# A change to a kernel

A Trainium2 kernel in Tile for eight cores. Each change is traced through the code before it is run; then its result is given, and at the end why.

## The inputs

From the reference program:

~~~python
D_MODEL = 1024
BATCH = 1
SEQ = 512
DEPTH = 2
GRID_W = 64
CTX_LEN = 256
N_HEADS = 16
HEAD_DIM = D_MODEL // N_HEADS
NA_ROWS = 8
NA_COLS = 16
CONV_WIDTH = 3
FFN_HIDDEN = -(-8 * D_MODEL // (3 * 256)) * 256
EPS = 1e-6
NEG_INF = -1e30
kernel_name = "hybrid_conv_natten_prefix_dit"
_drawn_inputs = setup_float32
def setup_float32(seed: int = 0) -> dict:
    key = jax.random.key(0)
    ks = jax.random.split(key, 18)
    D = D_MODEL
    n_conv = (DEPTH + 1) // 2
    n_attn = DEPTH // 2
    def nrm(k, shape):
        return jax.random.normal(k, shape, jnp.float32)
    def lin(k, shape, fan_in, gain=1.0):
        return nrm(k, shape) * (gain * fan_in ** -0.5)
    def norm_gain(k, shape):
        return 1.0 + 0.05 * nrm(k, shape)
    return {
        "x": nrm(ks[0], (BATCH, SEQ, D)),
        "c": nrm(ks[1], (BATCH, D)),
        "ctx": nrm(ks[2], (BATCH, CTX_LEN, D)),
        "c_ctx": nrm(ks[3], (D,)),
        "w_ada": lin(ks[4], (DEPTH, D, 6 * D), D, 0.5),
        "b_ada": 0.02 * nrm(ks[5], (DEPTH, 6 * D)),
        "norm_mix": norm_gain(ks[6], (DEPTH, D)),
        "norm_ffn": norm_gain(ks[7], (DEPTH, D)),
        "conv_w_in": lin(ks[8], (n_conv, D, 3 * D), D),
        "conv_w": lin(ks[9], (n_conv, CONV_WIDTH, D), CONV_WIDTH),
        "conv_w_out": lin(ks[10], (n_conv, D, D), D),
        "attn_w_qkv": lin(ks[11], (n_attn, D, 3 * D), D),
        "attn_q_norm": norm_gain(ks[12], (n_attn, HEAD_DIM)),
        "attn_k_norm": norm_gain(ks[13], (n_attn, HEAD_DIM)),
        "attn_rpb": 0.02 * nrm(ks[14], (n_attn, N_HEADS, 2 * NA_ROWS - 1, 2 * NA_COLS - 1)),
        "attn_w_out": lin(ks[15], (n_attn, D, D), D),
        "ffn_w_in": lin(ks[16], (DEPTH, D, 2 * FFN_HIDDEN), D),
        "ffn_w_out": lin(ks[17], (DEPTH, FFN_HIDDEN, D), FFN_HIDDEN),
    }
def setup_float32(seed=0):
    import zlib
    import numpy as np
    out = dict(_drawn_inputs(seed))
    spreads = {}
    factors = {'ctx': 2.89, 'norm_ffn': 2.809, 'attn_q_norm': 8.0, 'attn_k_norm': 8.0, 'attn_rpb': 200.0}
    for name, (base, spread) in spreads.items():
        noise = np.random.default_rng([zlib.crc32(name.encode()), seed]).standard_normal(out[name].shape)
        drawn = base * np.exp(spread * noise) if base else spread * noise
        out[name] = __import__('jax').numpy.asarray(drawn.astype(out[name].dtype))
    for name, factor in factors.items():
        out[name] = (out[name] * factor).astype(out[name].dtype)
    return out
def setup_inputs():
    return {k: jnp.asarray(v).astype(jnp.bfloat16) for k, v in setup_float32(0).items()}
~~~

## The kernel

This version passes the check below.

~~~python
from concourse import mybir
import concourse.bass as bass
from concourse.masks import make_identity
AF = mybir.ActivationFunctionType
ALU = mybir.AluOpType
AX = mybir.AxisListType
BF = mybir.dt.bfloat16
F32 = mybir.dt.float32
ALL = ("core_a", "core_b", "hbm")
GROUPS = [list(range(8))]
EPS = 1e-6
NEG = -1e30
D = 1024
HID = 2816
HS = HID // 8
def input_shard_spec():
    return {
        "c": (None, ALL),
        "c_ctx": (ALL,),
        "w_ada": (None, ALL, None),
        "conv_w": (None, None, ALL),
        "conv_w_out": (None, None, ALL),
        "attn_rpb": (None, ALL, None, None),
        "attn_w_out": (None, None, ALL),
        "ffn_w_out": (None, ALL, None),
    }
def kernel(tc, ins, outs):
    nc = tc.nc
    out = outs[0]
    from contextlib import ExitStack
    with ExitStack() as es:
        sb = es.enter_context(tc.sbuf_pool(name="sb", bufs=1))
        wk = es.enter_context(tc.sbuf_pool(name="wk", bufs=2))
        pp = es.enter_context(tc.psum_pool(name="pp", bufs=6))
        pa = es.enter_context(tc.psum_pool(name="pa", bufs=2))
        def big():
            return pp.tile([128, 512], F32, name="mm")
        def aux(dt=F32):
            return pa.tile([128, 512 if dt == F32 else 1024], dt, name="aux" if dt == F32 else "auxb", tag="aux")
        def pers(shape, dt, name, tag=None):
            return sb.tile(shape, dt, name=name, tag=tag or name)
        ET = mybir.EngineType
        es.enter_context(tc.manual_schedule(engines={ET.PE, ET.Activation, ET.DVE, ET.Pool, ET.SP}))
        pid_v = nc.vector.partition_id()
        pid_a = nc.scalar.partition_id()
        CH = ["A", "B", "C"]
        PW = 262
        modr0 = pers([128, 8, 32], F32, "modr0")
        modr1 = pers([128, 8, 6], F32, "modr1")
        modr2 = pers([128, 8, 14], F32, "modr2")
        zall = {c: pers([128, 8, 256], BF, "zall" + c) for c in CH}
        h1all = {c: pers([128, 8, PW], BF, "h1all" + c) for c in CH}
        rs0 = {c: pers([128, 8, 256], BF, "rs0" + c) for c in CH}
        h2all = {c: pers([128, 8, PW], BF, "h2all" + c) for c in CH}
        xall = {c: h2all[c][:].rearrange("p r f -> p (r f)")[:, 0:2048].rearrange("p (r k c) -> p r k c", r=8, k=8) for c in CH}
        oall = {"B": zall["A"], "C": zall["B"]}
        h3all = {"B": h1all["A"], "C": h1all["B"]}
        rs1 = {"B": rs0["A"], "C": rs0["B"]}
        fin = {"B": zall["C"], "C": rs0["C"]}
        recvs = [modr0, modr1, modr2] +  [d[c] for d in (zall, h1all, rs0, h2all) for c in CH] + \
                []
        cc = es.enter_context(tc.collective(replica_groups=GROUPS, shared_outs=[t[:] for t in recvs], sems=len(recvs) + 11))
        semi = [0]
        def send(dst, src, **kw):
            s = cc.sems[semi[0]]
            semi[0] += 1
            inc = cc.remote_dma_broadcast_einops(dst, src, remote_sem=s, **kw)
            cc.wait_inc(s, inc, acquire=[dst])
        AG = "R p f -> S p R f"
        A2A = "R p S f -> S p R f"
        SYNC = mybir.DependencyInfo(mybir.DependencyClass.Sync, mybir.DependencyReason.DATA)
        gate_on = [None]
        def gate(ins):
            gate_on[0] = ins
        def load(dst, src):
            i = nc.sync.dma_start(out=dst, in_=src)
            if gate_on[0] is not None:
                tc.add_manual_dep(i.ins, gate_on[0].ins.name, SYNC, reason="dma pacing")
                gate_on[0] = None
            return i
        cT = pers([128, 2], BF, "cT")
        wada = [pers([128, 6144], BF, "wada0", tag="wada")]
        prow = pers([128, 128], BF, "prow")
        prow2 = pers([35, 128], BF, "prow2")
        xtok = pers([96, 1024], BF, "xtok")
        wci = pers([128, 8, 3, 128], BF, "wci")
        xown = pers([128, 6, 128], BF, "xown")
        wco = pers([128, 8, 128], BF, "wco")
        nc.gpsimd.dma_start(out=cT[:, 0:1], in_=ins["c"].rearrange("b k -> k b"))
        nc.gpsimd.dma_start(out=cT[:, 1:2], in_=ins["c_ctx"].rearrange("(k b) -> k b", b=1))
        nc.scalar.preload_act_table_set("natural_log_exp_and_others")
        nc.scalar.dma_start(out=xtok[0:32, :], in_=ins["ctx"][0, bass.ds(pid_a * 32, 32), :])
        nc.scalar.dma_start(out=xtok[32:96, :], in_=ins["x"][0, bass.ds(pid_a * 64, 64), :])
        nc.scalar.dma_start(out=prow[0:96, :], in_=ins["b_ada"].rearrange("l (b c) -> (l b) c", c=128))
        nc.scalar.dma_start(out=prow[96:112, :], in_=ins["norm_mix"].rearrange("l (b c) -> (l b) c", c=128))
        nc.scalar.dma_start(out=prow[112:128, :], in_=ins["norm_ffn"].rearrange("l (b c) -> (l b) c", c=128))
        nc.vector.memset(prow2[:], 0.0)
        def load_wada(l, qs):
            for q in qs:
                load(wada[l][:, 1024 * q:1024 * q + 1024], ins["w_ada"][l, :, 1024 * q:1024 * q + 1024])
        def load_wco(q):
            load(wco[:, 4 * q:4 * q + 4], ins["conv_w_out"][0, 512 * q:512 * q + 512].rearrange("(k p) c -> p k c", p=128))
        def load_wci(j):
            for q in range(2):
                load(wci[:, 4 * q:4 * q + 4, j, :],
                     ins["conv_w_in"][0, 512 * q:512 * q + 512, bass.ds(pid_sp * 128 + j * 1024, 128)].rearrange("(k p) c -> p k c", p=128))
        load_wada(0, (0,))
        pid_sp = nc.sync.partition_id()
        load_wada(0, (1,))
        load_wci(2)
        load_wci(1)
        load(prow2[32:35, :], ins["conv_w"][0])
        load(prow2[0:30, 0:31], ins["attn_rpb"].rearrange("l h a b -> (l h a) b"))
        for i, nm in enumerate(("attn_q_norm", "attn_k_norm")):
            load(prow2[30 + i:31 + i, :].rearrange("o (h d) -> o h d", h=2), ins[nm][:, :].unsqueeze(1).to_broadcast([1, 2, 64]))
        wfi = []
        wfo = []
        def load_wfi(l, qs):
            if len(wfi) <= l:
                wfi.append(pers([128, 8, 2, HS], BF, "wfi%d" % l, tag="wfi"))
            for q in qs:
                for g in range(2):
                    load(wfi[l][:, 2 * q:2 * q + 2, g, :],
                         ins["ffn_w_in"][l, 256 * q:256 * q + 256, bass.ds(pid_sp * HS + g * HID, HS)].rearrange("(k p) c -> p k c", p=128))
        def load_wfo(l):
            wo = pers([128, 3, D], BF, "wfo%d" % l, tag="wfo")
            for k in range(2):
                load(wo[:, k, :], ins["ffn_w_out"][l, 128 * k:128 * k + 128, :])
            load(wo[0:96, 2, :], ins["ffn_w_out"][l, 256:352, :])
            wfo.append(wo)
        ident = pers([128, 128], BF, "ident")
        make_identity(nc, ident[:])
        identf = pers([128, 128], F32, "identf")
        ones = pers([128, 128], BF, "ones")
        nc.vector.memset(ones[:], 1.0)
        epst = pers([128, 1], F32, "epst")
        nc.vector.memset(epst[:], EPS)
        mhalf = pers([128, 4], F32, "mhalf")
        nc.vector.memset(mhalf[:], -0.5)
        bd = pers([128, 128], BF, "bd")
        sc = pers([128, 2], BF, "silc")
        ce = pers([128, 2], F32, "ce")
        nc.scalar.activation(ce[:], cT[:], AF.Exp, scale=-1.0)
        ce2 = pers([128, 2], F32, "ce2")
        nc.vector.tensor_scalar_add(ce2[:], ce[:], 1.0)
        nc.vector.reciprocal(ce2[:], ce2[:])
        nc.vector.tensor_mul(sc[:], cT[:], ce2[:])
        def ada(l, blocks):
            ps = aux()
            for i, b in enumerate(blocks):
                nc.tensor.matmul(ps[:, 2 * i:2 * i + 2], wada[l][:, 128 * b:128 * b + 128], sc[:], start=True, stop=True)
            return ps
        ss = pers([96, 2], F32, "ss")
        jk1 = wk.tile([96, 512], BF, name="jk1", bufs=1)
        jk2 = wk.tile([96, 512], BF, name="jk2", bufs=1)
        nc.scalar.activation(jk1[:], xtok[:, 0:512], AF.Square, accum_out=ss[:, 0:1])
        nc.vector.scalar_tensor_tensor(out=jk2[:], in0=xtok[:, 512:1024], scalar=1.0, in1=xtok[:, 512:1024], op0=ALU.mult, op1=ALU.mult, accum_out=ss[:, 1:2])
        sst = pers([96, 1], F32, "sst")
        nc.vector.tensor_add(sst[:], ss[:, 0:1], ss[:, 1:2])
        lnt = pers([96, 1], F32, "lnt")
        nc.scalar.activation(lnt[:], sst[:], AF.Ln, bias=epst[0:96, :], scale=1.0 / D)
        rst = pers([96, 1], F32, "rst")
        nc.scalar.activation(rst[:], lnt[:], AF.Exp, scale=-0.5)
        ps = ada(0, range(16))
        mp0 = pers([128, 32], F32, "mp0")
        nc.vector.tensor_copy(mp0[:], ps[:, 0:32])
        send(modr0[:], mp0[:], repeat=AG)
        dgx = pers([96, 96], BF, "dgx")
        nc.vector.tensor_scalar_mul(dgx[:], ident[0:96, 0:96], rst[:])
        ptx = [big() for _ in range(2)]
        for k in range(8):
            nc.tensor.matmul(ptx[k // 4][:, 96 * (k % 4):96 * (k % 4) + 96], xtok[:, 128 * k:128 * k + 128], dgx[:], start=True, stop=True)
        xs = pers([128, 3, 8, 32], BF, "xs")
        ptv = [p_[:, 0:384].rearrange("p (k c) -> p k c", c=96) for p_ in ptx]
        nc.vector.tensor_copy(xs[:, 0, 0:4, :], ptv[0][:, :, 0:32])
        gate(nc.scalar.copy(xs[:, 0, 4:8, :], ptv[1][:, :, 0:32]))
        load_wci(0)
        def send_x(t):
            send(xall[CH[t]].rearrange("p r k c -> p r (k c)"), xs[:, t].rearrange("p k c -> p (k c)"), repeat=AG)
        send_x(0)
        psb = aux(BF)
        nc.tensor.transpose(psb[:, 0:128], prow[:], ident[:])
        PB = pers([128, 128], F32, "PB")
        nc.vector.tensor_copy(PB[:], psb[:, 0:128])
        def warm(n):
            w_ = aux()
            for _ in range(n):
                nc.tensor.matmul(w_[:], ones[:], wada[0][:, 0:512], start=True, stop=True)
        warm(5)
        mod0 = pers([128, 16, 2], F32, "mod0")
        nc.vector.tensor_reduce(out=mod0[:].rearrange("p b c -> p (b c)"), in_=modr0[:].rearrange("p r f -> p f r"), axis=AX.X, op=ALU.add)
        nc.vector.tensor_add(mod0[:], mod0[:], PB[:, 0:16].unsqueeze(2).to_broadcast([128, 16, 2]))
        sA = pers([128, 8, 2], F32, "sA")
        nc.vector.scalar_tensor_tensor(out=sA[:], in0=mod0[:, 8:16, :], scalar=1.0, in1=PB[:, 96:104].unsqueeze(2).to_broadcast([128, 8, 2]), op0=ALU.add, op1=ALU.mult)
        for k in range(8):
            src = ptv[k // 4][:, k % 4, 32:96].rearrange("p (t c) -> p t c", c=32)
            if k < 4:
                nc.vector.tensor_scalar(out=xs[:, 1:3, k, :], in0=src, scalar1=sA[:, k, 0:1], scalar2=mod0[:, k, 0:1], op0=ALU.mult, op1=ALU.add)
            else:
                gx = nc.scalar.activation(xs[:, 1:3, k, :], src, AF.Identity, bias=mod0[:, k, 0:1], scale=sA[:, k, 0:1])
        gate(gx)
        load_wada(0, (2, 3, 4))
        load(xown[:, 0:2, :], ins["ctx"][0, :, bass.ds(pid_sp * 128, 128)].rearrange("(t p) c -> p t c", p=128))
        load_wco(0)
        send_x(1)
        send_x(2)
        xa = xall["A"]
        for k in range(8):
            if k % 3 == 2:
                nc.scalar.activation(xa[:, :, k, :], xa[:, :, k, :], AF.Identity, bias=mod0[:, k, 1:2], scale=sA[:, k, 1:2])
            else:
                nc.vector.tensor_scalar(out=xa[:, :, k, :], in0=xa[:, :, k, :], scalar1=sA[:, k, 1:2], scalar2=mod0[:, k, 1:2], op0=ALU.mult, op1=ALU.add)
        J = pers([31, 55], BF, "J")
        nc.gpsimd.memset(J[:], 0.0)
        nc.gpsimd.affine_select(out=J[:], in_=J[:], pattern=[[1, 55]], compare_op=ALU.not_equal, fill=1.0, base=-46, channel_multiplier=1)
        M16 = pers([16, 4, 16], F32, "M16")
        M8 = pers([16, 2, 8], F32, "M8")
        nc.gpsimd.memset(M16[:], 0.0)
        nc.gpsimd.memset(M8[:], 0.0)
        def keep_ge(ap, n, step, base, cm):
            nc.gpsimd.affine_select(out=ap, in_=ap, pattern=[[step, n]], compare_op=ALU.is_ge, fill=NEG, base=base, channel_multiplier=cm)
        keep_ge(M8[:, 0, :], 8, 1, 8, -1)
        keep_ge(M16[:, 0, 8:16], 8, -1, -9, 1)
        keep_ge(M16[:, 1, :], 16, 1, 0, -1)
        keep_ge(M16[:, 2, :], 16, -1, -1, 1)
        keep_ge(M16[:, 3, 0:8], 8, 1, 0, -1)
        keep_ge(M8[:, 1, :], 8, -1, -1, 1)
        def tok_rc(ap):
            return ap.rearrange("p (r c) -> p r c", c=32)
        def tok_cr(ap):
            return ap.rearrange("p (c r) -> p r c", r=8)
        zt = {"A": pers([128, 258], F32, "ztA"), "X": pers([128, 514], F32, "ztX")}
        nc.vector.memset(zt["A"][:, 0:1], 0.0)
        nc.vector.memset(zt["A"][:, 257:258], 0.0)
        nc.vector.memset(zt["X"][:, 0:1], 0.0)
        nc.vector.memset(zt["X"][:, 513:514], 0.0)
        def zview(ch, s):
            if ch == "A":
                return zt["A"][:, s:s + 256].rearrange("p (r c) -> p r c", c=32)
            o = 32 if ch == "C" else 0
            return zt["X"][:, s:s + 512].rearrange("p (r c) -> p r c", c=64)[:, :, o:o + 32]
        def conv_mm(ch, j):
            p_ = big()
            for k in range(8):
                nc.tensor.matmul(p_[:, 0:256], wci[:, k, j, :], xall[ch][:, :, k, :], start=(k == 0), stop=(k == 7))
            return p_
        def conv_cu(ch):
            pu = conv_mm(ch, 2)
            u = wk.tile([128, 256], F32, name="u")
            nc.scalar.copy(u[:], pu[:, 0:256])
            pc = conv_mm(ch, 1)
            nc.vector.tensor_mul(zview(ch, 1), tok_rc(pc[:, 0:256]), tok_rc(u[:]))
        def conv_b(ch):
            a = wk.tile([128, 256], F32, name="za")
            nc.scalar.mul(tok_rc(a[:]), zview(ch, 1), cw[:, 1:2])
            a2 = wk.tile([128, 256], F32, name="za2")
            nc.vector.scalar_tensor_tensor(out=tok_rc(a2[:]), in0=zview(ch, 0), scalar=cw[:, 0:1], in1=tok_rc(a[:]), op0=ALU.mult, op1=ALU.add)
            a3 = wk.tile([128, 256], F32, name="za3")
            nc.vector.scalar_tensor_tensor(out=tok_rc(a3[:]), in0=zview(ch, 2), scalar=cw[:, 2:3], in1=tok_rc(a2[:]), op0=ALU.mult, op1=ALU.add)
            pb = conv_mm(ch, 0)
            zs = pers([128, 256], BF, "zs" + ch)
            o_ = zs[:].rearrange("p (r c) -> p r c", c=32) if ch == "A" else tok_cr(zs[:])
            gate(nc.vector.tensor_mul(o_, tok_rc(pb[:, 0:256]), tok_rc(a3[:])))
            if ch == "A":
                load_wco(1)
                load_wfi(0, (0,))
            elif ch == "B":
                load(xown[:, 2:6, :], ins["x"][0, :, bass.ds(pid_sp * 128, 128)].rearrange("(t p) c -> p t c", p=128))
            gate_on[0] = None
            send(zall[ch][:], zs[:], repeat=AG)
        def norm_a(x1, s_ap, sh_ap, nm):
            pay = pers([128, PW], BF, "pay" + nm)
            sq = wk.tile([128, 256], BF, name="sq")
            nc.scalar.activation(sq[:], x1, AF.Square)
            nc.vector.tensor_scalar_mul(pay[:, 0:256], x1, s_ap)
            nc.vector.tensor_copy(pay[:, 256:257], sh_ap)
            nc.vector.memset(pay[:, 257:258], 0.0)
            return pay, sq
        def norm_b(ps_, dst, after=None):
            pay, sq = ps_
            ps = aux()
            for t in range(2):
                nc.tensor.matmul(ps[:, t:t + 1], sq[:, 128 * t:128 * t + 128], ones[:, 0:1], start=True, stop=True)
            nc.vector.tensor_copy(pay[:, 258:260], ps[:, 0:2])
            g_ = nc.vector.tensor_sub(pay[:, 260:262], ps[:, 0:2], pay[:, 258:260])
            send(dst[:], pay[:], repeat=AG)
            if after:
                gate(g_)
                after()
        def rn_a(all_):
            ms = wk.tile([128, 2], F32, name="ms")
            nc.vector.tensor_reduce(out=ms[:], in_=all_[:, :, 258:262].rearrange("p r (l t) -> p t r l", l=2), axis=AX.XY, op=ALU.add)
            ms2 = wk.tile([128, 2], F32, name="ms2")
            nc.vector.tensor_scalar(out=ms2[:], in0=ms[:], scalar1=1.0 / D, scalar2=EPS, op0=ALU.mult, op1=ALU.add)
            r_ = wk.tile([128, 2], F32, name="r_")
            nc.gpsimd.tensor_tensor(out=r_[:], in0=ms2[:], in1=mhalf[:, 0:2], op=ALU.pow)
            return r_
        def rn_d(r_):
            dd = wk.tile([128, 256], BF, name="dd")
            for t in range(2):
                nc.vector.tensor_scalar_mul(dd[:, 128 * t:128 * t + 128], ident[:], r_[:, t:t + 1])
            return dd
        def rn_b(dd):
            ps = aux()
            nc.tensor.matmul(ps[:, 0:256], ones[:], dd[:], start=True, stop=True)
            rb = wk.tile([128, 256], F32, name="rb")
            nc.scalar.copy(rb[:], ps[:, 0:256])
            return rb
        def own_mod(recv, l, j0, nj):
            m = pers([128, nj, 2], F32, "om%d_%d" % (l, j0))
            nc.vector.tensor_reduce(out=m[:].rearrange("p b c -> p (b c)"), in_=recv[:].rearrange("p r f -> p f r"), axis=AX.X, op=ALU.add)
            n_ = min(nj, 6)
            nc.vector.tensor_add(m[:, 0:n_], m[:, 0:n_], PBo[:, 6 * l + j0:6 * l + j0 + n_].unsqueeze(2).to_broadcast([128, n_, 2]))
            if nj > 6:
                nc.vector.tensor_add(m[:, 6:7], m[:, 6:7], PBo[:, 5:6].unsqueeze(2).to_broadcast([128, 1, 2]))
            return m
        def scaled(m_ap, g_ap, nm):
            s = pers([128, 2], F32, nm)
            nc.vector.scalar_tensor_tensor(out=s[:], in0=m_ap, scalar=1.0, in1=g_ap.to_broadcast([128, 2]), op0=ALU.add, op1=ALU.mult)
            return s
        ada_ps = {}
        def ada_mm(srcs, i0, nm):
            if nm not in ada_ps:
                ada_ps[nm] = aux()
            for i, (w_, b) in enumerate(srcs):
                nc.tensor.matmul(ada_ps[nm][:, 2 * (i0 + i):2 * (i0 + i) + 2], w_[:, 128 * b:128 * b + 128], sc[:], start=True, stop=True)
        def ada_fin(nj, dst, nm):
            mp = pers([128, 8, nj, 2], F32, "mpo" + nm)
            g_ = nc.vector.tensor_copy(mp[:], ada_ps[nm][:, 0:16 * nj].rearrange("p (j s c) -> p s j c", j=nj, s=8))
            send(dst[:], mp[:].rearrange("p s j c -> p s (j c)"), rearrange=A2A)
            return g_
        conv_cu("A")
        psb = aux(BF)
        nc.tensor.transpose(psb[:, 0:35], prow2[:], ident[0:35, 0:35])
        PC = pers([128, 35], F32, "PC")
        nc.vector.tensor_copy(PC[:], psb[:, 0:35])
        cw = PC[:, 32:35]
        conv_b("A")
        conv_cu("B")
        conv_cu("C")
        ada_mm([(wada[0], b) for b in range(16, 40)], 0, "0")
        gate(ada_fin(3, modr1, "0"))
        load_wfi(0, (1,))
        PBo = pers([128, 16], F32, "PBo")
        nc.vector.tensor_copy(PBo[:], PB[:].rearrange("p (g r) -> p g r", r=8)[:, :, bass.ds(pid_v, 1)].rearrange("p g o -> p (g o)"))
        conv_b("B")
        conv_b("C")
        xT = {c: pers([128, 256], F32, "xT" + c) for c in CH}
        pt = aux(BF)
        for t in range(2):
            nc.tensor.transpose(pt[:, 128 * t:128 * t + 128], xown[:, t, :], ident[:])
        nc.scalar.copy(xT["A"][:], pt[:, 0:256])
        def residual_x():
            pt = aux(BF)
            for t in range(4):
                nc.tensor.transpose(pt[:, 128 * t:128 * t + 128], xown[:, 2 + t, :], ident[:])
            for i, ch in enumerate("BC"):
                nc.scalar.copy(tok_cr(xT[ch][:]), pt[:, 0:512].rearrange("p (r c) -> p r c", c=64)[:, :, 32 * i:32 * i + 32])
        om0 = own_mod(modr1, 0, 2, 3)
        w5 = pers([128, 1024], BF, "w5")
        s2_0 = scaled(om0[:, 2, :], PBo[:, 14:15], "s2_0")
        x1 = {}
        def conv_out(ch):
            who = 1 if ch == "A" else 0
            ps = big()
            for k in range(8):
                nc.tensor.matmul(ps[:, 0:256], wco[:, k, :], zall[ch][:, k, :], start=(k == 0), stop=(k == 7))
            x1[ch] = pers([128, 256], F32, "x1" + ch)
            nc.vector.scalar_tensor_tensor(out=x1[ch][:], in0=ps[:, 0:256], scalar=om0[:, 0, who:who + 1], in1=xT[ch][:], op0=ALU.mult, op1=ALU.add)
            return norm_a(x1[ch][:], s2_0[:, who:who + 1], om0[:, 1, who:who + 1], "1" + ch)
        Rb = pers([31, 30], BF, "Rb")
        gG = pers([128, 1], F32, "gG")
        U = pers([16, 40, 30], BF, "U")
        TB = pers([16, 15, 2, 80], BF, "TB")
        SEG = {}
        tb_ops = []
        def u_mm(g):
            d0, nd = ((0, 16), (16, 16), (32, 8))[g]
            pu = aux()
            for i in range(nd):
                d = d0 + i - 8
                s0 = 31 - d
                nc.tensor.matmul(pu[0:16, 30 * i:30 * i + 30], J[:, s0:s0 + 16], Rb[:], start=True, stop=True)
            nc.scalar.copy(U[:, d0:d0 + nd, :].rearrange("p d f -> p (d f)"), pu[0:16, 0:30 * nd])
        o = 0
        for (seg, d, w, M) in ((("0", 0), 0, 8, M8[:, 0, :]), (("0", 1), 8, 16, M16[:, 0, :]), (("i", 0), -8, 16, M16[:, 1, :]),
                               (("i", 1), 8, 16, M16[:, 2, :]), (("3", 0), -8, 16, M16[:, 3, :]), (("3", 1), 8, 8, M8[:, 1, :])):
            SEG[seg] = (o, w)
            for h in range(2):
                tb_ops.append((d, w, M, h, o))
            o += w
        def tb(n):
            for _ in range(n):
                d, w, M, h, o = tb_ops.pop(0)
                uin = U[:, d + 8:d + 8 + w, :].rearrange("p w (h a) -> p h a w", h=2)
                nc.gpsimd.tensor_tensor(out=TB[:, :, h, o:o + w], in0=uin[:, h], in1=M.unsqueeze(1).to_broadcast([16, 15, w]), op=ALU.add)
        wada.append(pers([128, 6144], BF, "wada1", tag="wada"))
        def load_w1a():
            load(w5[:], ins["w_ada"][0, :, 5120:6144])
            load_wada(1, range(6))
        nA = conv_out("A")
        nc.scalar.copy(Rb[:], PC[0:31, 0:30])
        u_mm(0)
        norm_b(nA, h1all["A"], lambda: (load_wfi(0, (2, 3)), load_wfo(0)))
        residual_x()
        u_mm(1)
        nB = conv_out("B")
        u_mm(2)
        nc.vector.memset(bd[:], 0.0)
        nc.vector.memset(bd[0:64, 0:64], 1.0)
        nc.vector.memset(bd[64:128, 64:128], 1.0)
        nc.vector.tensor_copy(identf[:], ident[:])
        nc.vector.scalar_tensor_tensor(out=gG[:], in0=PC[:, 30:31], scalar=0.125, in1=PC[:, 31:32], op0=ALU.mult, op1=ALU.mult)
        norm_b(nB, h1all["B"], lambda: load_w1a())
        nC = conv_out("C")
        nc.scalar.preload_act_table_set("silu_and_others")
        wqkv = pers([128, 8, 3, 128], BF, "wqkv", tag="wqkv")
        wao = pers([128, 8, 128], BF, "wao", tag="wao")
        def load_wqkv():
            for j in (1, 2, 0):
                for q in range(2):
                    load(wqkv[:, 4 * q:4 * q + 4, j, :],
                         ins["attn_w_qkv"][0, 512 * q:512 * q + 512, bass.ds(pid_sp * 128 + j * 1024, 128)].rearrange("(k p) c -> p k c", p=128))
        def load_wao():
            for q in range(2):
                load(wao[:, 4 * q:4 * q + 4], ins["attn_w_out"][0, 512 * q:512 * q + 512].rearrange("(k p) c -> p k c", p=128))
        KT = ((0, 128), (128, 128), (256, 96))
        def ffn(l, all_, dst, hooks, rb=None, late=False):
            def hook(n):
                for f in hooks.get(n, ()):
                    f()
            hid = wk.tile([128, 3, 256], BF, name="hid", bufs=2)
            if rb is None:
                r_ = rn_a(all_)
            else:
                rb = rb()
            for m, (o, n) in enumerate(KT):
                pg, pu = big(), big()
                for ks in ((range(4), range(4, 6), range(6, 8)) if late and m == 0 else (range(8),)):
                    for p_, g in ((pg, 0), (pu, 1)):
                        for k in ks:
                            nc.tensor.matmul(p_[0:n, 0:257], wfi[l][:, k, g, o:o + n], all_[:, k, 0:257], start=(k == 0), stop=(k == 7))
                if rb is None:
                    rb = rn_b(rn_d(r_))
                bg = wk.tile([128, 2], F32, name="bg", bufs=4)
                nc.vector.tensor_copy(bg[0:n, 0:1], pg[0:n, 256:257])
                tg = wk.tile([128, 256], F32, name="tg")
                nc.vector.tensor_mul(tg[0:n, :], pg[0:n, 0:256], rb[0:n, :])
                sg = wk.tile([128, 256], F32, name="sg")
                nc.scalar.activation(sg[0:n, :], tg[0:n, :], AF.Silu, bias=bg[0:n, 0:1])
                nc.vector.tensor_copy(bg[0:n, 1:2], pu[0:n, 256:257])
                tu = wk.tile([128, 256], F32, name="tu")
                nc.vector.tensor_mul(tu[0:n, :], pu[0:n, 0:256], rb[0:n, :])
                nc.vector.scalar_tensor_tensor(out=hid[0:n, m, :], in0=tu[0:n, :], scalar=bg[0:n, 1:2], in1=sg[0:n, :], op0=ALU.add, op1=ALU.mult)
                hook("m%d" % m)
            part = wk.tile([128, 8, 256], BF, name="part", bufs=2)
            pso = {}
            def o_mm(mp, mm, ks):
                if mp not in pso:
                    pso[mp] = big()
                m = 2 * mp + mm
                for k in ks:
                    n = KT[k][1]
                    nc.tensor.matmul(pso[mp][:, 256 * mm:256 * mm + 256], wfo[l][0:n, k, 128 * m:128 * m + 128], hid[0:n, k, :], start=(k == 0), stop=(k == 2))
            def o_ev(mp):
                eng = nc.scalar.copy if mp % 2 == 0 else nc.vector.tensor_copy
                return eng(part[:, 2 * mp:2 * mp + 2, :].rearrange("p a f -> p (a f)"), pso[mp][:])
            for mp in range(4):
                o_mm(mp, 0, (0, 1))
            for mp in range(4):
                o_mm(mp, 0, (2,))
                o_mm(mp, 1, (0, 1, 2))
                g_ = o_ev(mp)
                hook("o%d" % mp)
            send(dst[:], part[:], rearrange=A2A)
            gate(g_)
            hook("end")
            gate_on[0] = None
        def ffn_sum(rs, g_ap, xin, xout):
            ps = big()
            for r in range(8):
                nc.tensor.matmul(ps[:, 0:256], ident[:], rs[:, r, :], start=(r == 0), stop=(r == 7))
            nc.vector.scalar_tensor_tensor(out=xout, in0=ps[:, 0:256], scalar=g_ap, in1=xin, op0=ALU.mult, op1=ALU.add)
        x2 = {c: pers([128, 256], F32, "x2" + c) for c in CH}
        m1 = {}
        nrm = {}
        def sum2_a(ch):
            who = 1 if ch == "A" else 0
            ffn_sum(rs0[ch], m1["om"][:, 6, who:who + 1], x1[ch][:], x2[ch][:])
            nrm["2" + ch] = norm_a(x2[ch][:], m1["s1"][:, who:who + 1], m1["om"][:, 0, who:who + 1], "2" + ch)
        def sum2_b(ch):
            norm_b(nrm["2" + ch], h2all[ch], load_ffn1 if ch == "C" else None)
        def load_ffn1():
            load_wfi(1, range(4))
            load_wfo(1)
        def mods1():
            om = m1["om"] = own_mod(modr2, 1, 0, 7)
            m1["s1"] = scaled(om[:, 1, :], PBo[:, 13:14], "s1_1")
            m1["s2"] = scaled(om[:, 4, :], PBo[:, 15:16], "s2_1")
        rn = {}
        def pre_a(nm, all_):
            return lambda: rn.__setitem__(nm, rn_a(all_))
        def pre_d(nm):
            return lambda: rn.__setitem__(nm, rn_d(rn[nm]))
        def pre_b(nm):
            return lambda: rn.__setitem__(nm, rn_b(rn[nm]))
        a1 = [(wada[1], b) for b in range(48)] + [(w5, b) for b in range(8)]
        a1o = list(range(56))
        def ada1(lo, hi):
            return lambda: ada_mm(a1[lo:hi], lo, "1")
        ffn(0, h1all["A"], rs0["A"], {"m0": [lambda: norm_b(nC, h1all["C"]), lambda: tb(2)],
                                      "m1": [pre_a("1B", h1all["B"]), lambda: tb(2)],
                                      "m2": [pre_d("1B"), ada1(48, 56), ada1(0, 8), pre_b("1B")],
                                      "o0": [ada1(8, 24)], "o1": [ada1(24, 40), lambda: tb(2)], "o2": [ada1(40, 48)], "o3": [lambda: ada_fin(7, modr2, "1")], "end": [load_wqkv]}, late=True)
        ffn(0, h1all["B"], rs0["B"], {"m0": [lambda: tb(2), pre_a("1C", h1all["C"])], "m1": [mods1, lambda: sum2_a("A"), lambda: tb(2)],
                                      "m2": [pre_d("1C"), lambda: sum2_b("A"), pre_b("1C"), lambda: tb(2)], "end": [load_wao]}, rb=lambda: rn["1B"])
        Bias = pers([128, 8, 2, 80], BF, "Bias")
        for r in range(8):
            nc.sync.dma_start(out=Bias[16 * r:16 * r + 16, :, :, :], in_=TB[:, 7 - r:15 - r, :, :])
        ffn(0, h1all["C"], rs0["C"], {"m0": [pre_a("A", h2all["A"])], "m1": [lambda: sum2_a("B"), pre_d("A")], "m2": [lambda: sum2_b("B"), pre_b("A")]}, rb=lambda: rn["1C"])
        nc.scalar.preload_act_table_set("natural_log_exp_and_others")
        qn = pers([128, 512], BF, "qn")
        kn = pers([128, 512], BF, "kn")
        knc = pers([128, 256], BF, "knc")
        vT = pers([128, 512], BF, "vT")
        vTc = pers([128, 256], BF, "vTc")
        OFF = {"A": 0, "B": 0, "C": 256}
        pj = {}
        rbs = {}
        tt = {}
        sqq = {}
        def q_mm(ch, j):
            ps = pj[j] = big()
            for k in range(8):
                nc.tensor.matmul(ps[:, 0:257], wqkv[:, k, j, :], h2all[ch][:, k, 0:257], start=(k == 0), stop=(k == 7))
        def q_t(ch, j):
            ps = pj[j]
            rb = rbs[ch]
            bq = wk.tile([128, 1], F32, name="bq", bufs=6)
            nc.vector.tensor_copy(bq[:], ps[:, 256:257])
            t = wk.tile([128, 256], F32, name="qt", bufs=4)
            nc.vector.tensor_mul(t[:], ps[:, 0:256], rb[:])
            if j == 2:
                dst = vTc[:] if ch == "A" else vT[:, OFF[ch]:OFF[ch] + 256]
                nc.vector.tensor_scalar_add(dst, t[:], bq[:])
                return
            sq = wk.tile([128, 256], BF, name="sqq", bufs=3)
            nc.scalar.activation(sq[:], t[:], AF.Square, bias=bq[:])
            tt[j] = (t, bq, sq)
            if j == 0:
                tt["q2"] = wk.tile([128, 256], F32, name="qt2", bufs=1)
                nc.vector.tensor_scalar(out=tt["q2"][:], in0=t[:], scalar1=bq[:], scalar2=gG[:, 0:1], op0=ALU.add, op1=ALU.mult)
        rqs = {}
        def q_n1(ch, j):
            p2 = aux()
            nc.tensor.matmul(p2[:, 0:256], bd[:], tt[j][2][:], start=True, stop=True)
            ln = wk.tile([128, 256], F32, name="ln")
            nc.scalar.activation(ln[:], p2[:, 0:256], AF.Ln, bias=epst[:], scale=1.0 / 64)
            rq = rqs[j] = wk.tile([128, 256], F32, name="rq")
            nc.scalar.activation(rq[:], ln[:], AF.Exp, scale=-0.5)
        def q_n2(ch, j):
            off = OFF[ch]
            t, bq, _ = tt[j]
            r_ = rqs[j]
            if j == 1:
                dst = knc[:] if ch == "A" else kn[:, off:off + 256]
                nc.vector.scalar_tensor_tensor(out=dst, in0=t[:], scalar=bq[:], in1=r_[:], op0=ALU.add, op1=ALU.mult)
            else:
                nc.vector.tensor_mul(qn[:, off:off + 256].rearrange("p (j r c) -> p j r c", j=2, r=8),
                                     tt["q2"][:].rearrange("p (j c r) -> p j r c", j=2, r=8), r_[:].rearrange("p (j c r) -> p j r c", j=2, r=8))
        V = pers([128, 7, 128], BF, "V")
        BLK = ((0, 64), (64, 128), (192, 128), (320, 128), (448, 64))
        def v_blk(bs):
            pt = aux(BF)
            for i, b in enumerate(bs):
                o, n = BLK[b] if b < 5 else (128 * (b - 5), 128)
                nc.tensor.transpose(pt[0:n, 128 * i:128 * i + 128], (vT if b < 5 else vTc)[:, o:o + n], ident[:])
            for i, b in enumerate(bs):
                n = BLK[b][1] if b < 5 else 128
                nc.vector.tensor_copy(V[0:n, b, :], pt[0:n, 128 * i:128 * i + 128])
        opay = {c: pers([128, 256], BF, "opay" + c) for c in "BC"}
        st = {}
        def att_s(j, h):
            hs = slice(64 * h, 64 * h + 64)
            ps = big()
            off = 0
            offs = []
            lq = qn[hs, 128 * j:128 * j + 128]
            nc.tensor.matmul(ps[:, 0:256], lq, knc[hs, :], start=True, stop=True)
            offs = [(0, 128, 5), (128, 128, 6)]
            off = 256
            for bi in ((1, 0) if j == 0 else (0, 1)):
                b = j + bi
                c0, n = BLK[b]
                so, sw = SEG[("0ii3"[j], bi)]
                nc.tensor.matmul(ps[:, off:off + n], lq, kn[hs, c0:c0 + n], start=True, stop=False)
                nc.tensor.matmul(ps[:, off:off + n], ident[:], Bias[:, :, h, so:so + sw].rearrange("p r w -> p w r"), start=False, stop=True)
                offs.append((off, n, b))
                off += n
            nm = wk.tile([128, 1], F32, name="nm", bufs=4)
            nc.vector.tensor_reduce(out=nm[:], in_=ps[:, 0:off], axis=AX.X, op=ALU.max, negate=True)
            st[j, h] = (ps, nm, offs, off)
        def att_e(j, h):
            ps, nm, offs, nt = st[j, h]
            P = wk.tile([128, 512], BF, name="P", bufs=4)
            sm = wk.tile([128, 1], F32, name="sm", bufs=4)
            nc.scalar.activation(P[:, 0:nt], ps[:, 0:nt], AF.Exp, bias=nm[:], accum_out=sm[:])
            st[j, h] = (P, sm, offs)
        def att_t(j, h, eng=0):
            P, sm, offs = st[j, h]
            pT = pp.tile([128, 1024], BF, name="pT", tag="mm")
            for i, (o, n, b) in enumerate(offs):
                nc.tensor.transpose(pT[0:n, 128 * i:128 * i + 128], P[:, o:o + n], ident[:])
            PT = wk.tile([128, 512], BF, name="PT", bufs=3)
            cp = nc.vector.tensor_copy if eng else nc.scalar.copy
            if offs[3][1] == 128:
                cp(PT[:], pT[:, 0:512])
            else:
                cp(PT[:, 0:384], pT[:, 0:384])
                cp(PT[0:64, 384:512], pT[0:64, 384:512])
            st[j, h] = (PT, sm, offs)
        po = {}
        def att_o(j, h):
            hs = slice(64 * h, 64 * h + 64)
            PT, sm, offs = st[j, h]
            if h == 0:
                po[j] = (big(), wk.tile([128, 128], BF, name="ob"))
            pq, ob = po[j]
            for i, (o, n, b) in enumerate(offs):
                nc.tensor.matmul(pq[:, hs], PT[0:n, 128 * i:128 * i + 128], V[0:n, b, hs], start=(i == 0), stop=(i == 3))
            rc = wk.tile([128, 1], F32, name="rc", bufs=4)
            nc.vector.reciprocal(rc[:], sm[:])
            nc.vector.tensor_scalar_mul(ob[:, hs], pq[:, hs], rc[:])
        def att_f(j):
            ob = po[j][1]
            pf = aux(BF)
            nc.tensor.transpose(pf[:, 0:128], ob[:], ident[:])
            c = "BC"[j // 2]
            nc.vector.tensor_copy(opay[c][:, 128 * (j % 2):128 * (j % 2) + 128].rearrange("p (c r) -> p r c", r=8),
                                  pf[:, 0:128].rearrange("p (r c) -> p r c", c=16))
            if j % 2 == 1:
                send(oall[c][:], opay[c][:], repeat=AG)
        rbs["A"] = rn["A"]
        q_mm("A", 1)
        q_mm("A", 2)
        q_t("A", 1)
        pre_a("B", h2all["B"])()
        q_t("A", 2)
        q_mm("B", 1)
        q_n1("A", 1)
        pre_d("B")()
        q_mm("B", 0)
        rbs["B"] = rn_b(rn["B"])
        q_n2("A", 1)
        q_t("B", 1)
        sum2_a("C")
        q_t("B", 0)
        q_mm("B", 2)
        q_n1("B", 1)
        sum2_b("C")
        q_n1("B", 0)
        q_t("B", 2)
        q_n2("B", 1)
        q_n2("B", 0)
        v_blk((5, 6))
        v_blk((0, 1))
        att_s(0, 0)
        att_s(0, 1)
        att_e(0, 0)
        att_e(0, 1)
        pre_a("C", h2all["C"])()
        q_mm("C", 1)
        att_t(0, 0)
        pre_d("C")()
        q_mm("C", 2)
        rbs["C"] = rn_b(rn["C"])
        att_t(0, 1)
        q_t("C", 1)
        att_o(0, 0)
        q_n1("C", 1)
        q_t("C", 2)
        q_mm("C", 0)
        att_o(0, 1)
        att_f(0)
        q_n2("C", 1)
        v_blk((2, 3, 4))
        x3 = {}
        def attn_out(c):
            ps = big()
            for k in range(8):
                nc.tensor.matmul(ps[:, 0:256], wao[:, k, :], oall[c][:, k, :], start=(k == 0), stop=(k == 7))
            x3[c] = pers([128, 256], F32, "x3" + c)
            nc.vector.scalar_tensor_tensor(out=x3[c][:], in0=ps[:, 0:256], scalar=m1["om"][:, 2, 0:1], in1=x2[c][:], op0=ALU.mult, op1=ALU.add)
            nrm["3" + c] = norm_a(x3[c][:], m1["s2"][:, 0:1], m1["om"][:, 3, 0:1], "3" + c)
        order = [(j, h) for j in range(1, 4) for h in range(2)]
        n_it = len(order)
        att_s(*order[0])
        att_s(*order[1])
        att_e(*order[0])
        q_t("C", 0)
        att_e(*order[1])
        q_n1("C", 0)
        q_n2("C", 0)
        for i in range(n_it + 1):
            if i + 2 < n_it:
                att_s(*order[i + 2])
            if i < n_it:
                att_t(*order[i], eng=(i % 3 == 2))
            if i + 2 < n_it:
                att_e(*order[i + 2])
            if i == 5:
                attn_out("B")
            if i >= 1:
                att_o(*order[i - 1])
                if order[i - 1][1] == 1:
                    att_f(order[i - 1][0])
        norm_b(nrm["3B"], h3all["B"])
        nc.scalar.preload_act_table_set("silu_and_others")
        x4 = {c: pers([128, 256], F32, "x4" + c) for c in "BC"}
        og = out[0].rearrange("(r c) d -> c r d", c=64)
        def fin_a(c):
            ffn_sum(rs1[c], m1["om"][:, 5, 0:1], x3[c][:], x4[c][:])
        def fin_b(c):
            i = "BC".index(c)
            pt = aux()
            for t in range(2):
                nc.tensor.transpose(pt[:, 128 * t:128 * t + 128], x4[c][:, 128 * t:128 * t + 128], identf[:])
            fp = pers([128, 2, 128], BF, "fp" + c)
            nc.vector.tensor_copy(fp[:].rearrange("p t f -> p (t f)"), pt[:, 0:256])
            fv = fin[c][:].rearrange("p r f -> p (r f)").rearrange("p (t r f) -> p t r f", t=2, r=8)
            send(fv, fp[:], repeat="R p t f -> S p t R f")
            for t in range(2):
                for hf in range(2):
                    eng = nc.sync if t == 0 or c == "B" else nc.scalar
                    eng.dma_start(out=og[32 * i + 16 * t + 8 * hf:32 * i + 16 * t + 8 * hf + 8], in_=fv[64 * hf:64 * hf + 64, t].rearrange("p r f -> p (r f)"))
        ffn(1, h3all["B"], rs1["B"], {"m1": [lambda: attn_out("C")], "m2": [lambda: norm_b(nrm["3C"], h3all["C"])], "o2": [pre_a("3C", h3all["C"])], "o3": [pre_d("3C"), pre_b("3C")]})
        ffn(1, h3all["C"], rs1["C"], rb=lambda: rn["3C"], hooks={"m1": [lambda: fin_a("B")], "m2": [lambda: fin_b("B")]})
        fin_a("C")
        fin_b("C")
~~~

## The check

Each version is built for the chip and then run in the instruction-level simulator with its race detector on. The run must end, and the outputs must be finite and agree with the reference within bounds. A version can fail by a data race, a semaphore race, a deadlock, NaN or inf, wrong values, a read of memory that it has not written, or a refusal by the build. The simulator fills memory that was never written with NaN and refuses most reads of bytes that still belong to an earlier tile. Tile gives a tile its slot at its first write; tiles of one tag take their slots in the order in which the code first writes them, while other ready work may be reordered; a deadlock over slots is found when the kernel is built.

## Change 1, to the kernel above

~~~diff
--- before.py
+++ after.py
@@ -337,13 +337,16 @@
         cw = PC[:, 32:35]
         conv_b("A")
         conv_cu("B")
-        conv_cu("C")
         ada_mm([(wada[0], b) for b in range(16, 40)], 0, "0")
         gate(ada_fin(3, modr1, "0"))
         load_wfi(0, (1,))
+        conv_cu("C")
         PBo = pers([128, 16], F32, "PBo")
         nc.vector.tensor_copy(PBo[:], PB[:].rearrange("p (g r) -> p g r", r=8)[:, :, bass.ds(pid_v, 1)].rearrange("p g o -> p (g o)"))
         conv_b("B")
+        om0 = own_mod(modr1, 0, 2, 3)
+        w5 = pers([128, 1024], BF, "w5")
+        s2_0 = scaled(om0[:, 2, :], PBo[:, 14:15], "s2_0")
         conv_b("C")
         xT = {c: pers([128, 256], F32, "xT" + c) for c in CH}
         pt = aux(BF)
@@ -356,9 +359,6 @@
                 nc.tensor.transpose(pt[:, 128 * t:128 * t + 128], xown[:, 2 + t, :], ident[:])
             for i, ch in enumerate("BC"):
                 nc.scalar.copy(tok_cr(xT[ch][:]), pt[:, 0:512].rearrange("p (r c) -> p r c", c=64)[:, :, 32 * i:32 * i + 32])
-        om0 = own_mod(modr1, 0, 2, 3)
-        w5 = pers([128, 1024], BF, "w5")
-        s2_0 = scaled(om0[:, 2, :], PBo[:, 14:15], "s2_0")
         x1 = {}
         def conv_out(ch):
             who = 1 if ch == "A" else 0
@@ -376,7 +376,7 @@
         tb_ops = []
         def u_mm(g):
             d0, nd = ((0, 16), (16, 16), (32, 8))[g]
-            pu = aux()
+            pu = big()
             for i in range(nd):
                 d = d0 + i - 8
                 s0 = 31 - d
@@ -398,21 +398,22 @@
         def load_w1a():
             load(w5[:], ins["w_ada"][0, :, 5120:6144])
             load_wada(1, range(6))
+        nc.scalar.copy(Rb[:], PC[0:31, 0:30])
         nA = conv_out("A")
-        nc.scalar.copy(Rb[:], PC[0:31, 0:30])
         u_mm(0)
+        u_mm(1)
+        residual_x()
         norm_b(nA, h1all["A"], lambda: (load_wfi(0, (2, 3)), load_wfo(0)))
-        residual_x()
-        u_mm(1)
+        u_mm(2)
+        warm(2)
         nB = conv_out("B")
-        u_mm(2)
         nc.vector.memset(bd[:], 0.0)
         nc.vector.memset(bd[0:64, 0:64], 1.0)
         nc.vector.memset(bd[64:128, 64:128], 1.0)
         nc.vector.tensor_copy(identf[:], ident[:])
         nc.vector.scalar_tensor_tensor(out=gG[:], in0=PC[:, 30:31], scalar=0.125, in1=PC[:, 31:32], op0=ALU.mult, op1=ALU.mult)
+        nC = conv_out("C")
         norm_b(nB, h1all["B"], lambda: load_w1a())
-        nC = conv_out("C")
         nc.scalar.preload_act_table_set("silu_and_others")
         wqkv = pers([128, 8, 3, 128], BF, "wqkv", tag="wqkv")
         wao = pers([128, 8, 128], BF, "wao", tag="wao")
@@ -508,12 +509,12 @@
         a1o = list(range(56))
         def ada1(lo, hi):
             return lambda: ada_mm(a1[lo:hi], lo, "1")
-        ffn(0, h1all["A"], rs0["A"], {"m0": [lambda: norm_b(nC, h1all["C"]), lambda: tb(2)],
-                                      "m1": [pre_a("1B", h1all["B"]), lambda: tb(2)],
-                                      "m2": [pre_d("1B"), ada1(48, 56), ada1(0, 8), pre_b("1B")],
+        ffn(0, h1all["A"], rs0["A"], {"m0": [lambda: norm_b(nC, h1all["C"]), pre_a("1B", h1all["B"]), lambda: tb(2)],
+                                      "m1": [pre_d("1B"), lambda: tb(2)],
+                                      "m2": [pre_b("1B"), ada1(48, 56), ada1(0, 8)],
                                       "o0": [ada1(8, 24)], "o1": [ada1(24, 40), lambda: tb(2)], "o2": [ada1(40, 48)], "o3": [lambda: ada_fin(7, modr2, "1")], "end": [load_wqkv]}, late=True)
-        ffn(0, h1all["B"], rs0["B"], {"m0": [lambda: tb(2), pre_a("1C", h1all["C"])], "m1": [mods1, lambda: sum2_a("A"), lambda: tb(2)],
-                                      "m2": [pre_d("1C"), lambda: sum2_b("A"), pre_b("1C"), lambda: tb(2)], "end": [load_wao]}, rb=lambda: rn["1B"])
+        ffn(0, h1all["B"], rs0["B"], {"m0": [lambda: tb(2), pre_a("1C", h1all["C"])], "m1": [pre_d("1C"), mods1, lambda: sum2_a("A"), lambda: tb(2)],
+                                      "m2": [pre_b("1C"), lambda: sum2_b("A"), lambda: tb(2)], "end": [load_wao]}, rb=lambda: rn["1B"])
         Bias = pers([128, 8, 2, 80], BF, "Bias")
         for r in range(8):
             nc.sync.dma_start(out=Bias[16 * r:16 * r + 16, :, :, :], in_=TB[:, 7 - r:15 - r, :, :])
@@ -658,32 +659,37 @@
         q_mm("B", 2)
         q_n1("B", 1)
         sum2_b("C")
+        warm(4)
         q_n1("B", 0)
         q_t("B", 2)
+        v_blk((5, 6))
+        warm(2)
         q_n2("B", 1)
         q_n2("B", 0)
-        v_blk((5, 6))
         v_blk((0, 1))
         att_s(0, 0)
         att_s(0, 1)
         att_e(0, 0)
         att_e(0, 1)
         pre_a("C", h2all["C"])()
+        warm(2)
         q_mm("C", 1)
         att_t(0, 0)
         pre_d("C")()
+        rbs["C"] = rn_b(rn["C"])
         q_mm("C", 2)
-        rbs["C"] = rn_b(rn["C"])
+        q_t("C", 1)
         att_t(0, 1)
-        q_t("C", 1)
+        q_n1("C", 1)
         att_o(0, 0)
-        q_n1("C", 1)
+        q_mm("C", 0)
         q_t("C", 2)
-        q_mm("C", 0)
+        q_n2("C", 1)
+        q_t("C", 0)
         att_o(0, 1)
+        q_n1("C", 0)
+        v_blk((2, 3, 4))
         att_f(0)
-        q_n2("C", 1)
-        v_blk((2, 3, 4))
         x3 = {}
         def attn_out(c):
             ps = big()
@@ -695,13 +701,11 @@
         order = [(j, h) for j in range(1, 4) for h in range(2)]
         n_it = len(order)
         att_s(*order[0])
+        att_e(*order[0])
+        q_n2("C", 0)
         att_s(*order[1])
-        att_e(*order[0])
-        q_t("C", 0)
         att_e(*order[1])
-        q_n1("C", 0)
-        q_n2("C", 0)
-        for i in range(n_it + 1):
+        for i in range(n_it + 2):
             if i + 2 < n_it:
                 att_s(*order[i + 2])
             if i < n_it:
@@ -710,11 +714,13 @@
                 att_e(*order[i + 2])
             if i == 5:
                 attn_out("B")
-            if i >= 1:
+            if 1 <= i <= n_it:
                 att_o(*order[i - 1])
-                if order[i - 1][1] == 1:
-                    att_f(order[i - 1][0])
-        norm_b(nrm["3B"], h3all["B"])
+            if i == n_it:
+                norm_b(nrm["3B"], h3all["B"])
+            if i in (3, 5, 7):
+                att_f(order[i - 2][0])
+        warm(10)
         nc.scalar.preload_act_table_set("silu_and_others")
         x4 = {c: pers([128, 256], F32, "x4" + c) for c in "BC"}
         og = out[0].rearrange("(r c) d -> c r d", c=64)
~~~

### Trace

1. The diff, hunk by hunk.
 - Hunk 1: `conv_cu("C")` goes after the mod exchange; `om0`, `w5`, `s2_0` go before `conv_b("C")`. Touches tag "mm", `zt["X"]`, `modr1`.
 - Hunk 2: the old place of `om0`, `w5`, `s2_0` is emptied.
 - Hunk 3: `u_mm` takes its PSUM tile from `big()` (tag "mm") and not `aux()`.
 - Hunk 4: `Rb` copied earlier; `u_mm`, `residual_x`, `norm_b`, `conv_out` reordered; `warm(2)` added, reading `wada[0]` and `ones` into an aux tile.
 - Hunk 5: `pre_a`, `pre_d`, `pre_b` hooks of the first two ffn calls come earlier.
 - Hunk 6: `warm(4)`, `warm(2)`, `warm(2)` in the attention lead-in; the q and v steps are reordered.
 - Hunk 7: `att_e`, `att_s`, `q_n2` reordered.
 - Hunk 8: the loop runs to `n_it + 2`, with `norm_b(nrm["3B"])` and `att_f` by index; `warm(10)` after it.

2. Hunk 1. Does `conv_b("B")` read the C half of `zt["X"]` before it is written? `conv_cu("C")` still precedes `PBo` and both `conv_b` calls, so both halves are written first. `om0` reads `modr1`, whose send with `acquire=[dst]` is inside `ada_fin(3, modr1, "0")`, earlier in the text. `PBo` is copied before `conv_b("B")`. `w5` is only named there; its first write remains in `load_w1a`. The hunk closes.

3. Hunk 3. A tile of `big()` is [128, 512] F32, one bank. `u_mm` uses 30 * 16 = 480 columns, so it fits. Around hunk 4 the "mm" tiles live at once are those of `conv_out` and `u_mm`, each evacuated by the next `scalar_tensor_tensor` or `scalar.copy` in its own function, so fewer than six are held. `Rb` is copied from `PC[0:31, 0:30]` before `u_mm(0)`, and `PC` was evacuated before `conv_b("A")`.

4. Hunk 4, tag "sq" with two buffers. `norm_a` writes sq for A, B and C in that order. A's is read in `norm_b(nA)` before `conv_out("B")`. With `conv_out("C")` now ahead of `norm_b(nB)`, B and C are live together: two tiles in two slots. That holds. `residual_x` fills `xT["B"]` and `xT["C"]` before `conv_out("B")` and `conv_out("C")` read them.

5. The `warm` helper. Its line is `nc.tensor.matmul(w_[:], ones[:], wada[0][:, 0:512], start=True, stop=True)`. It names `wada[0]`, the tile called "wada0", made with `tag="wada"` in pool `sb`, which has `bufs=1`. The second tile, `wada.append(pers([128, 6144], BF, "wada1", tag="wada"))`, shares that single slot of 12288 bytes per partition. Its first write is the DMA in `load_wada(1, range(6))`, called from `load_w1a`, passed to `norm_b(nB, ...)`. The question is on which side of this write each `warm` call lies.
 - `warm(5)`, old: far before it.
 - `warm(2)` of hunk 4: before `nB = conv_out("B")`, and so before `norm_b(nB, ...)`. It reads wada0 while wada0 holds the slot, with the bytes loaded by `load_wada(0, (0,))`. This call closes.
 - `warm(4)`, `warm(2)`, `warm(2)` of hunk 6 and `warm(10)` of hunk 8: all after `sum2_b("C")`, long after both ffn(0) calls on A and B. They still name `wada[0]`.

6. What follows for the slot. A tile's release depends on all its accessors, and wada1 can take its one slot only after wada0's release. wada0's last accessor is now the tenth matmul of `warm(10)`, after the attention loop. So the first `load` of `load_wada(1, ...)` on the sync queue must wait for that matmul on the tensor engine.

7. Can the tensor engine reach `warm(4)` without wada1? `tc.manual_schedule(engines={ET.PE, ...})` keeps PE in text order. In ffn(0, A), hook "m2" runs `ada1(48, 56)`, then `ada1(0, 8)`. With `a1 = [(wada[1], b) for b in range(48)] + [(w5, b) for b in range(8)]`, items 48 to 55 read `w5`, which is loaded just before wada1 and arrives. Items 0 to 7 read `wada[1][:, 0:1024]`, the first wada1 bytes. That matmul waits for the DMA of `load_wada(1, (0,))`.
 The circle is: the wada1 DMA waits for the release of wada0; the release waits for `warm(4)` to `warm(10)` on PE; those stand behind `ada1(0, 8)` on PE; that waits for the wada1 DMA. Nothing in it depends on timing. The Trainium skill's TensorE page states that MATMULs start and complete in program order, so the hardware cannot slip a warm matmul ahead either.

8. Could the circle be broken by another reading of the lines? `warm` is defined once and indexes `wada[0]`, not `wada[-1]`. No other tile is written under the name wada0. Giving wada1 a different slot in pool `sb` would need `bufs` above 1 or another tag; `pers` passes `tag=tag or name`, so both carry "wada". The passing code had no late call of `warm`, so there wada0's last reader was `ada_mm(... "0")`, before `load_w1a`. The circle stands.

9. The remaining places, briefly.
 - Hunk 5: `rn_a` for 1B now follows `norm_b(nC, ...)` and ffn A's own `rn_b`; tags "r_" and "rb" hold two each, and no third is live. `ada_ps["1"]` and the tile of `pre_b` fit the two aux slots.
 - Hunk 6: `rbs["C"]` is the third "rb" after A, whose last reader `q_t("A", 2)` is past. "qt2" with one buffer: `q_n2("B", 0)` reads before `q_t("C", 0)` writes.
 - Hunk 8: i runs 0 to 7; `att_f` falls at i = 3, 5, 7 with `order[1]`, `order[3]`, `order[5]`, that is j = 1, 2, 3. "ob" has two buffers: at i = 5 j = 3 takes the slot of j = 1, freed at i = 3. `send(oall["B"])` at i = 3 precedes `attn_out("B")` at i = 5; C's send at i = 7 precedes `attn_out("C")` in the ffn. The number of sends is unchanged, so `cc.sems` suffices.

10. Weighing. The reorderings close on slot counts and order. The late `warm` calls extend the life of wada0 past the first write of wada1 in a one-slot tag, while PE needs wada1 earlier. This is certain on every schedule and should be met while the kernel is built, before any value is computed. A stale read of the reused bytes would be the other form of the same fault, but the release waits for all accessors, so the circular wait comes first. The forecast is a deadlock over the "wada" slot.

Verdict before the run: it deadlocks (chance of passing: 3 in 100).

### Result

The version deadlocked.

~~~text
concourse.bass_interp.DeadlockException: Deadlock detected!
Tile wada1_482 (needed by I-619, InstDMACopy from kernel.py::76) is waiting for a slot of tag 'wada' of pool 'sb' (bufs=1); all of that tag's slots are held by wada0_131.
If the tiles on a line above must be live at the same time, raise bufs= for their tag or give some of them another tag.
Core 0, ins I-620, InstDMACopy from kernel.py::76 deadlocked waiting for instruction I-619, InstDMACopy from kernel.py::76 to start in instruction I-620
Core 0, ins I-621, InstDMACopy from kernel.py::76 deadlocked waiting for instruction I-620, InstDMACopy from kernel.py::76 to start in instruction I-621
Core 0, ins I-762, InstMatmult from kernel.py::326 deadlocked waiting for instruction I-619, InstDMACopy from kernel.py::76 to complete in instruction I-762
Core 0, ins I-763, InstMatmult from kernel.py::326 deadlocked waiting for instruction I-619, InstDMACopy from kernel.py::76 to complete in instruction I-763
Core 0, ins I-763, InstMatmult from kernel.py::326 deadlocked waiting for instruction I-762, InstMatmult from kernel.py::326 to start in instruction I-763
Core 0, ins I-764, InstMatmult from kernel.py::326 deadlocked waiting for instruction I-762, InstMatmult from kernels/tile_own_b6bb1
~~~

## Trying a fix

Steps 5 to 7 found this. wada0_131 is the held slot and wada1_482 its waiting successor; I-619 is the stalled wada1 DMA and I-762, likely the first matmul of `ada1(0, 8)`, waits for it. `warm` needs an operand that is never replaced; `wci` is one.

~~~diff
--- before.py
+++ after.py
@@ -186,5 +186,5 @@
             w_ = aux()
             for _ in range(n):
-                nc.tensor.matmul(w_[:], ones[:], wada[0][:, 0:512], start=True, stop=True)
+                nc.tensor.matmul(w_[:], ones[:], wci[:, 0:4, 2, :], start=True, stop=True)
         warm(5)
         mod0 = pers([128, 16, 2], F32, "mod0")
~~~

With no late reader of wada0, its last use is the mod matmuls, ahead of `load_w1a`. `wci` has its own tag, and its slice of 4 x 128 = 512 columns is loaded by `load_wci(2)` before `warm(5)`, behind no gate. Strided moving operands already occur in `conv_mm`. No tile, space or semaphore is added. A fault in the reordered attention steps could have been hidden, but their slot counts close on a recount. Chance of passing: 90 in 100.

The patched version passed the check.

The pass confirms that the late readers of `wada[0]` were the fault, and the reordered hunks passed with it, though none was run alone. The patched version was not run on a chip. The patch cures the fault and keeps every `warm` call. It gives up the independence of `warm(5)` from the `wci` load. A second place is the tag: one of its own for wada1 would cost 12288 bytes per partition.

## Why change 1 failed

The deciding rule is that a tile keeps its slot until its last access, read or write, is done; it comes from Tile's slot rule and the message. An engine in `manual_schedule` keeps text order, so a late reader there cannot move ahead of a matmul that needs the next tile of the slot. Before the change the last reader of wada0 was `ada_mm(..., 0, "0")`, ahead of `load_w1a`.

On a chip. The build stops while the instructions are being ordered, so no program exists and nothing reaches a chip.

The trace in hindsight. The forecast of the trace was right. Steps 5 to 7 decided it: the one-slot tag, the late readers of wada0, and the tensor-engine order that puts `ada1(0, 8)` ahead of them.

Step 9 is false in one place: "`rbs["C"]` is the third "rb" after A". The order is A, B, C, so C is the second after A; it does take A's slot, and the closing reason holds. Step 1 also lists the new loop bound `n_it + 2` under hunk 8; that line stands in hunk 7, which changes nothing in the argument.

The pass of the patched version, which keeps the reorderings, bears out the closings of steps 2 to 4 and 9 together in the simulator. No second fault showed.

To carry over. When a call of a helper is added later in a kernel, check which tile the helper reads or writes by name, and whether a later tile of the same tag must take that tile's slot before that call can run. It must where the tag has no other slot for it, as with `bufs=1` here, and work that the call has to follow, such as an earlier instruction on the same in-order engine, needs the later tile.
